# A change to a kernel

A Trainium2 kernel in raw Bass for eight cores. Each change is traced through the code before it is run; then its result is given, and at the end why.

## The inputs

From the reference program:

~~~python
D_MODEL = 1024
BATCH = 1
SEQ = 512
DEPTH = 1
N_MEM = 256
EPS = 1e-6
ATTN_HEADS = 8
ATTN_KV_HEADS = 2
ATTN_HEAD_DIM = 64
WINDOW = 128
ATTN_BLOCK = 128
REL_BUCKETS = 32
REL_MAX_DIST = 128
DN_HEADS = 8
DN_KEY_DIM = 64
DN_VALUE_DIM = 64
DN_CONV = 5
DN_CHUNK = 64
MEM_HEADS = 4
MEM_HEAD_DIM = 128
D_FF = 2816
FFN_CONV = 3
N_BRANCH = 3
ATTN_Q = ATTN_HEADS * ATTN_HEAD_DIM
ATTN_KV = ATTN_KV_HEADS * ATTN_HEAD_DIM
DN_QK = DN_HEADS * DN_KEY_DIM
DN_V = DN_HEADS * DN_VALUE_DIM
MEM_Q = MEM_HEADS * MEM_HEAD_DIM
IN_SPLITS = (ATTN_Q, ATTN_KV, ATTN_KV, DN_QK, DN_QK, DN_V, DN_V, 2 * DN_HEADS, 2 * DN_HEADS, MEM_Q, N_BRANCH * D_MODEL)
D_IN = sum(IN_SPLITS)
kernel_name = "hybrid_gated_swa_deltanet_memory_encoder"
_drawn_inputs = setup_inputs
def setup_inputs(seed: int = 0) -> dict:
    key = jax.random.key(seed)
    ks = jax.random.split(key, 26)
    f32 = jnp.float32
    L = DEPTH
    def nrm(k, shape, scale):
        return jax.random.normal(k, shape, f32) * scale
    def gain(k, shape):
        return 1.0 + 0.05 * jax.random.normal(k, shape, f32)
    dt = jnp.exp(jax.random.uniform(ks[9], (L, 2, DN_HEADS), f32, math.log(1e-3), math.log(1e-1)))
    return {
        "x": nrm(ks[0], (BATCH, SEQ, D_MODEL), 1.0),
        "mem": nrm(ks[1], (BATCH, N_MEM, D_MODEL), 1.0),
        "rel_bias_table": nrm(ks[2], (REL_BUCKETS, ATTN_HEADS), 0.5),
        "norm_mix_g": gain(ks[3], (L, D_MODEL)),
        "w_in": nrm(ks[4], (L, D_MODEL, D_IN), D_MODEL ** -0.5),
        "attn_q_norm_g": gain(ks[5], (L, ATTN_HEAD_DIM)),
        "attn_k_norm_g": gain(ks[6], (L, ATTN_HEAD_DIM)),
        "attn_sink": nrm(ks[7], (L, ATTN_HEADS), 1.0),
        "dn_conv_w": nrm(ks[8], (L, DN_CONV, 2 * DN_QK + DN_V), DN_CONV ** -0.5),
        "dn_a_log": jnp.log(jax.random.uniform(ks[10], (L, 2, DN_HEADS), f32, 1.0, 16.0)),
        "dn_dt_bias": dt + jnp.log(-jnp.expm1(-dt)),
        "dn_out_norm_g": gain(ks[11], (L, DN_VALUE_DIM)),
        "mem_norm_g": gain(ks[12], (L, D_MODEL)),
        "mem_w_kv": nrm(ks[13], (L, D_MODEL, 2 * MEM_Q), D_MODEL ** -0.5),
        "mem_q_norm_g": gain(ks[14], (L, MEM_HEAD_DIM)),
        "mem_k_norm_g": gain(ks[15], (L, MEM_HEAD_DIM)),
        "w_br_attn": nrm(ks[16], (L, ATTN_Q, D_MODEL), ATTN_Q ** -0.5),
        "w_br_dn": nrm(ks[17], (L, DN_V, D_MODEL), DN_V ** -0.5),
        "w_br_mem": nrm(ks[18], (L, MEM_Q, D_MODEL), MEM_Q ** -0.5),
        "w_out": nrm(ks[19], (L, D_MODEL, D_MODEL), D_MODEL ** -0.5),
        "norm_ffn_g": gain(ks[20], (L, D_MODEL)),
        "ffn_w_up": nrm(ks[21], (L, D_MODEL, 2 * D_FF), D_MODEL ** -0.5),
        "ffn_conv_w": nrm(ks[22], (L, FFN_CONV, 2 * D_FF), FFN_CONV ** -0.5),
        "ffn_conv_b": nrm(ks[23], (L, 2 * D_FF), 0.01),
        "ffn_w_down": nrm(ks[24], (L, D_FF, D_MODEL), D_FF ** -0.5),
    }
def setup_inputs(seed=0):
    import zlib
    import numpy as np
    out = dict(_drawn_inputs(seed))
    spreads = {}
    factors = {'attn_q_norm_g': 8.0,
     'attn_k_norm_g': 8.0,
     'attn_sink': 8.0,
     'dn_out_norm_g': 15.179,
     'mem_norm_g': 8.0,
     'mem_q_norm_g': 8.0,
     'mem_k_norm_g': 8.0,
     'ffn_conv_b': 30.087,
     'rel_bias_table': 8.0,
     'norm_ffn_g': 6.062}
    for name, (base, spread) in spreads.items():
        noise = np.random.default_rng([zlib.crc32(name.encode()), seed]).standard_normal(out[name].shape)
        drawn = base * np.exp(spread * noise) if base else spread * noise
        out[name] = __import__('jax').numpy.asarray(drawn.astype(out[name].dtype))
    for name, factor in factors.items():
        out[name] = (out[name] * factor).astype(out[name].dtype)
    return out
~~~

## The kernel

This version passes the check below. Parts that the changes do not touch are left out, as marked.

~~~python
import numpy as np
import concourse.bass as bass
from concourse import mybir
from contextlib import ExitStack
CORES = 8
D, SEQ, P = 1024, 512, 128
KT = D // P
N_MEM = 256
MT = N_MEM // P
D_FF = 2816
EPS = 1e-6
AH, AKV, AD = 8, 2, 64
WINDOW, BUCKETS, MAX_DIST = 128, 32, 128
DH, DK = 8, 64
TAPS, CHUNK = 5, 64
# ... lines 16 to 27 left out
OWN = SEQ // CORES
T = OWN + 2
HALF = T // 2
HALO = TAPS // 2
PIECE = CHUNK + 2 * HALO
OTHERS = CORES - 1
OWN_W = T + 2 * HALO
XW = 548
# ... lines 36 to 38 left out
OWN_COLS = OWN_W
# ... lines 40 to 46 left out
X_COL = [0] + [OWN_W + P * t for t in range(XT - 1)]
X_N = [OWN_W] + [P] * (XT - 2) + [XW - OWN_W - P * (XT - 2)]
# ... lines 49 to 51 left out
RAW_N, HI_N = 5, 3
RAW_MORE, HI_MORE = (4, 3, 5), (3, 0, 2)
# ... lines 54 to 58 left out
def places(core):
    ahead = [(OWN * j + 1, 1) for j in range(core + 1, CORES)]
    before = [(OWN * j - 1, 0) for j in range(core)]
# ... lines 62 to 66 left out
def core_constants(core):
# ... lines 68 to 76 left out
    parts = {"ident": np.eye(P), "exchange": np.pad(np.eye(T)[::-1], ((0, P - T), (0, 0)))}
    upto, after, incl, strict = [], [], [], []
# ... lines 79 to 105 left out
    key = OWN * core - 1 - WINDOW + np.arange(KEYS)
# ... lines 107 to 118 left out
    at = 0
# ... lines 120 to 131 left out
def product_units(key):
    kind = key[0]
    if kind == "dn":
        return [("w_in", 0, KT, [(C_DN + DN_W + key[1] * P, P)])]
    if kind == "dq":
        return [("w_in", 0, KT, [(C_DN + key[1] * P, P)])]
    if kind == "akv":
        return [("w_in", 4 * i, 4, [(C_AKV, 2 * ATTN_KV)]) for i in range(2)]
    if kind in ("aq", "mq", "z"):
        return [("w_in", 2 * i, 2, [({"aq": C_AQ, "mq": C_MQ, "z": C_DZ}[kind], 512)]) for i in range(4)]
    if kind == "gate":
        return [("w_in", 2 * i, 2, [(C_GATE + (0, 2, 1)[key[1]] * D + 512 * key[2], 512)]) for i in range(4)]
    if kind == "mkv":
        return [("mem_w_kv", 2 * i, 2, [(512 * key[1], 512)]) for i in range(4)]
    if kind == "by":
        return [(("w_br_attn", "w_br_mem", "w_br_dn")[key[1]], 2 * i, 2, [(512 * key[2], 512)]) for i in range(2)]
    if kind == "wout":
        return [("w_out", 2 * i, 2, [(512 * key[1], 512)]) for i in range(4)]
    if kind == "up":
        return [("ffn_w_up", 2 * i, 2, [(256 * key[1], 256), (D_FF + 256 * key[1], 256)]) for i in range(4)]
# ... lines 152 to 157 stand in the diff
           "mqT": 1, "mkT": 2, "mscore": 2, "mtrans": 2, "mout": 1, "decs": 1, "dec": 1, "levw": 1, "levy": 1, "uw": 1, "mn": 1,
           "chain": 2, "scanv": 1, "scans": 1, "zT": 1, "oT": 1, "mgT": 1, "h2T": 1, "upT": 1}
PRODUCTS = ("dn", "dq", "bap", "akv", "aq", "mkv", "mq", "z", "gate", "by", "wout", "up", "down")
POOL_SCALES = 3
SQUARES = 4
# ... lines 163 to 165 left out
KEEP_CLOCK = {"levw": 1, "levy": 1, "uw": 1, "mn": 1, "decs": 1, "attn_p": 2, "mtrans": 2, "mkT": 2, "aT": 2, "attn_o": 3, "mout": 3, "zT": 2, "oT": 4}
PARTS = {kind: 2 for kind in ("aq", "mq", "z", "gate", "by", "mkv")}
def pieces(*key):
    return [("piece", key, i, part) for i in range(max(1, len(product_units(key)))) for part in range(PARTS.get(key[0], 1))]
def slot_stages(s):
    units = [(s, hb) for hb in range(2)]
    stages = [[("decs",) + u for u in units], [("dec",) + u for u in units], [("levw",) + u + (0,) for u in units]]
    for l in range(1, LEVELS):
        stages += [[("levw",) + u + (l,) for u in units], [("levy",) + u + (l,) for u in units]]
    return stages + [[("uw",) + u for u in units]] + ([[("mn",) + u for u in units]] if s >= 2 else [])
# ... lines 176 to 187 left out
def walk_order():
# ... lines 189 to 199 left out
    first = pieces("mkv", 0)
# ... lines 201 to 213 left out
    first = next(i for i, stage in enumerate(lane) if ("mn", 5, 1) in stage) + 1
    for k, st in enumerate([("state0",)] + [("chain", k) for k in range(1, OTHERS)]):
# ... lines 216 to 220 left out
    for st in lane:
# ... lines 222 to 230 left out
    merge, first, second = pieces("by", 2, 1), pieces("wout", 0), pieces("wout", 1)
# ... lines 232 to 241 left out
ORDER = walk_order()
G_FIRST, D_FIRST, U_FIRST, NTH, UNITS, LAST_USE, UNIT_DONE = {}, {}, {}, {}, [], [], []
G_AT, D_AT, USED_AT = 0, 0, 0
for PLACE, STEP in enumerate(ORDER):
    NTH[STEP] = sum(o[0] == STEP[0] for o in ORDER[:PLACE])
    D_FIRST[STEP] = D_AT
    D_AT += D_FILLS.get(STEP[0], 0)
    if STEP[0] == "piece":
        KEY, PART = STEP[1], STEP[2:]
        if PART == (0, 0):
            G_FIRST[KEY], U_FIRST[KEY] = G_AT, len(UNITS)
            G_AT += G_FILLS.get(KEY[0], 1)
        if product_units(KEY) and PART[1] == PARTS.get(KEY[0], 1) - 1:
            UNITS.append(product_units(KEY)[PART[0]])
            LAST_USE.append(PLACE)
            if STEP == pieces(*KEY)[-1]:
                UNIT_DONE.append(("g_full", G_FIRST[KEY] + G_FILLS.get(KEY[0], 1)))
            else:
                USED_AT += 1
                UNIT_DONE.append(("unit_used", USED_AT))
def ends_unit(st):
# ... lines 263 to 291 stand in the diff
        SPLIT_AT = max(SPLIT_AT, LAST_USE[BEFORE])
    else:
        SPLIT_AT = max(SPLIT_AT + 1, ORDER.index(AREAS_FREE[2 if NUMBER >= HI_SINCE[2] else 0]))
    if NUMBER >= U_FIRST[("up", 0)] + UP_SPLIT_EARLY and NUMBER not in BY_POOL:
        SPLIT_AT = max(SPLIT_AT, ORDER.index(("h2T", 1)))
    SPLITS[SPLIT_AT].append(NUMBER)
def encoder_layer(nc, W, out, stop=None):
    F, R = mybir.dt.float32, mybir.dt.float32r
    ALU, ACT, AX = mybir.AluOpType, mybir.ActivationFunctionType, mybir.AxisListType
    X = AX.X
    order = ORDER if stop is None else ORDER[:stop]
    n_units = sum(map(ends_unit, order))
    ctx = ExitStack()
    with ctx:
# ... lines 306 to 308 left out
        def place(name, shape, offset, dt=F):
# ... lines 310 to 313 left out
        def after(name, shape, dt=F):
            return place(name, shape, at_end[0], dt)
        def signal(name):
            return ctx.enter_context(nc.semaphore(name))
        cst = place("cst", [P, N_CONST], 0)
        par = after("par", [P, N_PARAM])
        ring0 = at_end[0]
        raw = after("raw", [P, RAW_N, UNIT])
# ... lines 322 to 328 stand in the diff
        mq_n = after("mq_n", [P, MEM_Q])
        st_x = after("st_x", [P, 16])
        st_a = after("st_a", [P, 16])
        st_d = after("st_d", [P, TILES + 1, DH])
# ... lines 333 to 352 left out
        hT_hi = place("hT_hi", [P, KT, XW], l0, R)
        hT_lo = after("hT_lo", [P, KT, XW], R)
# ... lines 355 to 397 left out
        memT_hi = after("memT_hi", [P, KT, N_MEM], R)
        memT_lo = after("memT_lo", [P, KT, N_MEM], R)
        assert early_end <= bias0
        g_mem = after("g_mem", [P, D])
        hkey_hi = after("hkey_hi", [P, KT, 2, P], R)
        hkey_lo = after("hkey_lo", [P, KT, 2, P], R)
        bias = place("bias", [T, AH, KEYS], bias0)
        sc = after("sc", [T, 4, KEYS])
        pT = after("pT", [P, 3, 4, T])
        mkT = after("mkT", [P, MH, N_MEM])
        mqT = after("mqT", [P, MH, T])
# ... lines 409 to 418 stand in the diff
        w_lo_more = place("w_lo_more", [P, RAW_MORE[0], UNIT], bias0, R)
        w_hi_more = after("w_hi_more", [P, HI_MORE[0], UNIT], R)
        assert at_end[0] <= room_end
        at_end[0] = here
# ... lines 423 to 425 left out
        w_lo_chain = place("w_lo_chain", [P, RAW_MORE[1], UNIT], mn_end - RAW_MORE[1] * UNIT * 4, R)
# ... lines 427 to 431 left out
        m_hi = after("m_hi", [P, KT, T], R)
        m_lo = after("m_lo", [P, KT, T], R)
        h2_hi = after("h2_hi", [P, KT, T], R)
        h2_lo = after("h2_lo", [P, KT, T], R)
# ... lines 436 to 440 left out
        gb = [ctx.enter_context(nc.psum_tensor(f"g_bank{i}", [P, 512], F)) for i in range(G_N)]
        db = [ctx.enter_context(nc.psum_tensor(f"d_bank{i}", [P, 512], F)) for i in range(D_N)]
        bias_rows = nc.dram_tensor("bias_rows", (AH, BIAS_N), F)
        def const(name, rows=slice(0, P), cols=None):
# ... lines 445 to 452 left out
        def param(name, i=0, n=1, rows=slice(0, P)):
            return par[rows, PARAM_COLS[name] + i:PARAM_COLS[name] + i + n]
        g_full, d_full = signal("g_full"), signal("d_full")
        g_free = [signal(f"g_free{i}") for i in range(G_N)]
        d_free = [signal(f"d_free{i}") for i in range(D_N)]
        raw_loaded = [signal(f"raw_loaded{i}") for i in range(RAW_N + sum(RAW_MORE))]
        hi_made, lo_made, unit_used = signal("hi_made"), signal("lo_made"), signal("unit_used")
        pool_hi_made, pool_lo_made = signal("pool_hi_made"), signal("pool_lo_made")
        act_step, dve_step, pool_step, pe_step = (signal(n) for n in ("act_step", "dve_step", "pool_step", "pe_step"))
        x_in = [signal(f"x_in{t}") for t in range(XT)]
        ident_in, gmix_in, params_in, consts_in, mem_in, gmem_in, ba_in, table_in, bias_out, bias_in, xo_in, gffn_in, stored = (signal(n) for n in (
            "ident_in", "gmix_in", "params_in", "consts_in", "mem_in", "gmem_in", "ba_in", "table_in", "bias_out", "bias_in", "xo_in", "gffn_in", "stored"))
        table_ready, ss_made, var_made, sqrt_made, x_scaled, m_scaled, part_hi, hown_made = (signal(n) for n in (
            "table_ready", "ss_made", "var_made", "sqrt_made", "x_scaled", "m_scaled", "part_hi", "hown_made"))
        hkey_made = signal("hkey_made")
        tap_made, dn_silu, ba_rounded, ba_split, sp_made, softplus_made, beta_made, slots_made = (signal(n) for n in (
            "tap_made", "dn_silu", "ba_rounded", "ba_split", "sp_made", "softplus_made", "beta_made", "slots_made"))
        dn_inverse, dn_scaled, a_scaled, mk_scaled, mq_scaled, bias_masked, keys_scaled, keys_squared = (signal(n) for n in (
# ... lines 471 to 478 stand in the diff
        ROOTS = {st: i for i, st in enumerate(st for st in ORDER if st[0] in ("xn", "mxn", "dnnorm", "anorm", "mqnorm", "osum", "x2norm") or st == ("mknorm", 1))}
        ROOT_SS = {st: i for i, st in enumerate(st for st in ORDER if st[0] in ("xn", "mxn"))}
        HI_AT, hi_count = {}, 0
        for st in ORDER:
# ... lines 483 to 489 stand in the diff
            return ap.rearrange("p (h d) -> p h d", d=64)
        def unit_no(s, hb):
            return 2 * (s % 2) + hb
        def of_nth(st):
# ... lines 494 to 503 left out
        def raw_of(u):
            return in_ring(RAW_PLACE[u][0], raw, raw_more, raw_chain, raw_late)
        def lo_of(u):
            return in_ring(RAW_PLACE[u][0], w_lo, w_lo_more, w_lo_chain, w_lo_late)
# ... lines 508 to 511 left out
        def wait_for_unit(engine, u):
            slot, _, nth = RAW_PLACE[u]
            engine.wait_ge(raw_loaded[slot], 16 * nth)
            before = HI_PLACE[u][1]
# ... lines 516 to 521 left out
        def by_rows(unit, u):
            return unit.rearrange("p (k c) -> p k c", k=UNITS[u][2])
# ... lines 524 to 528 left out
        def decay_of(kind, s, hb, rows=slice(0, P)):
# ... lines 530 to 532 left out
        def _(sync):
# ... lines 534 to 540 left out
            def load_unit(u):
                slot, before, _ = RAW_PLACE[u]
# ... lines 543 to 548 left out
                sync.dma_start(raw_of(u), W["stream"][u]).then_inc(raw_loaded[slot], 16)
# ... lines 550 to 562 left out
            for st in order:
# ... lines 564 to 567 left out
                if st == pieces("mkv", 1)[-1]:
                    sync.wait_ge(bias_out, 16)
                    sync.wait_ge(g_full, G_FIRST[st[1]] + MT)
                    band = bass.AP(tensor=bias_rows, offset=0, ap=[[1, T], [BIAS_N, AH], [1, KEYS]])
                    sync.dma_start(bias[:], band).then_inc(bias_in, 16)
                if st == ("oT",):
                    sync.wait_ge(o_scaled, 1)
                    sync.dma_start(xo[:], W["xs"][0, HALO:HALO + T, :]).then_inc(xo_in, 16)
# ... lines 576 to 587 left out
        def _(pe):
            mm = nc.tensor.matmul
# ... lines 590 to 607 left out
            def transposes(f, sources, perm, rows):
                bank = d_claim(f)
                keep_clock(bank)
                for i, src in enumerate(sources):
                    last = nc.tensor.transpose(bank[:, i * rows:(i + 1) * rows], src, perm)
                last.then_inc(d_full, 1)
            ident66 = const("ident", slice(0, T), (0, T))
            exchange = const("exchange", slice(0, T))
            def product_piece(key, i, part_):
                kind, units = key[0], product_units(key)
                fg, f_count, parts = G_FIRST[key], G_FILLS.get(key[0], 1), PARTS.get(key[0], 1)
                first, final = (i, part_) == (0, 0), (i, part_) == (max(1, len(units)) - 1, parts - 1)
                banks = [g_claim(fg + b) if first else gb[(fg + b) % G_N] for b in range(f_count)]
                if kind == "bap":
                    pe.wait_ge(ba_split, 1)
                    for k in range(KT):
                        for n, (w, x_) in enumerate(((ba_hi, hT_hi), (ba_hi, hT_lo), (ba_lo, hT_hi))):
                            for b in range(2):
                                last = mm(banks[b][0:4 * DH, 0:BANK_W], w[:, k, :], x_[:, k, b * BANK_W:(b + 1) * BANK_W],
                                          start=(k == 0 and n == 0), stop=(k == KT - 1 and n == 2))
                    last.then_inc(g_full, 2)
# ... lines 629 to 634 stand in the diff
                for k in mine:
                    kt = k0 + k
                    for n in range(3):
                        start, stop = first and k == 0 and n == 0, final and k == nk - 1 and n == 2
                        w, part = ((hi, 0), (hi, 1), (lo, 0))[n]
                        if kind in ("dn", "dq"):
                            x_ = (hT_hi, hT_lo)[part]
                            width = BANK_W if kind == "dn" else DQ_W
                            for b in range(f_count):
                                last = mm(banks[b][:, 0:width], w[:, k, :], x_[:, kt, b * BANK_W:b * BANK_W + width], start=start, stop=stop)
                            continue
                        if kind == "akv":
                            beside, x_ = (hkey_hi, hkey_lo)[part][:, kt], (hT_hi, hT_lo)[part][:, kt, :]
                            for b, src in enumerate((beside[:, 0, :], x_[:, HALO:HALO + P], beside[:, 1, :])):
                                last = mm(banks[b][:, 0:2 * ATTN_KV], src, w[:, k, :], start=start, stop=stop)
                            continue
                        if kind == "mkv":
                            x_ = (memT_hi, memT_lo)[part]
# ... lines 653 to 663 stand in the diff
                        else:
                            rows, src = T, (act_hi, act_lo)[part][:, kt, :]
                        for b in range(f_count):
                            last = mm(banks[b][0:rows, :], src, w[:, k, 512 * b:512 * b + 512], start=start, stop=stop)
                if final:
                    last.then_inc(g_full, f_count)
                elif part_ == parts - 1:
                    last.then_inc(unit_used, 1)
            def ready_for(key):
# ... lines 673 to 682 left out
                elif kind in ("aq", "mq", "z", "gate"):
                    pe.wait_ge(hown_made, 1)
                elif kind == "by":
                    evacuated((D_FIRST[("attn_o", 1)], D_FIRST[("mout",)], D_FIRST[("oT",)])[key[1]])
            def decs(s, hb):
# ... lines 688 to 691 left out
                mm(bank[:, 0:HB * CHUNK], slot_mask("after", s), dec[:, b, 0].rearrange("p h c -> p (h c)"), start=True, stop=True).then_inc(d_full, 1)
# ... lines 693 to 812 left out
            def scans(s, hb):
                f, b = D_FIRST[st], unit_no(s, hb)
                bank = d_claim(f)
                pe.wait_ge(vn_made, of_nth(st) + 1)
# ... lines 817 to 829 left out
            for st in order:
# ... lines 831 to 848 left out
                elif kind == "bias_a":
# ... lines 850 to 853 left out
                    mm(bank[0:AH, 0:BIAS_N], btab[0:BUCKETS + 1, :], const("pick", slice(0, BUCKETS + 1)), start=True, stop=True).then_inc(d_full, 1)
# ... lines 855 to 878 left out
                elif kind == "nat":
# ... lines 880 to 882 left out
                    src = dqs if j == 2 else dns
# ... lines 884 to 903 left out
                elif kind == "attn_s":
# ... lines 905 to 907 left out
                    for i in range(4):
# ... lines 909 to 911 left out
                        mm(bank[0:T, 0:KEYS], aqT[r, h // 2, :], akT[r, g, :], start=True, stop=True).then_inc(d_full, 1)
# ... lines 913 to 983 left out
                elif kind == "oT":
                    bank = d_claim(f)
                    for c in range(4):
                        pe.wait_ge(o_scaled, c // 2 + 1)
                        last = nc.tensor.transpose(bank[:, c * P:(c + 1) * P], o_nat[:, c * P:(c + 1) * P], const("ident"))
                    last.then_inc(d_full, 1)
                elif kind == "mgT":
                    j = a[0]
                    pe.wait_ge(m_merged, j + 1)
                    transposes(f, [merged[:, (4 * j + i) * P:(4 * j + i + 1) * P] for i in range(4)], ident66, T)
                elif kind == "h2T":
                    j = a[0]
                    pe.wait_ge(x2_scaled, j + 1)
# ... lines 997 to 1002 left out
        def _(act):
            steps = [0]
            copy, activation = nc.scalar.copy, nc.scalar.activation
# ... lines 1006 to 1009 left out
            def splits(place_):
                for u in SPLITS[place_]:
# ... lines 1012 to 1014 left out
                    copy(hi_of(u), raw_of(u)).then_inc(hi_made, 1)
            def filled(f):
                act.wait_ge(d_full, f + 1)
                return db[f % D_N]
            def g_filled(f):
                act.wait_ge(g_full, f + 1)
# ... lines 1021 to 1024 left out
            def free(ins, f):
                ins.then_inc(d_free[f % D_N], 1)
            def g_done(ins, f):
                ins.then_inc(g_free[f % G_N], 1)
            def silu_of(c):
                if c < 8:
# ... lines 1031 to 1033 left out
                    src = dnc[:, c % 3, :]
# ... lines 1035 to 1042 left out
            def product_out(key):
                kind = key[0]
                fg = G_FIRST[key]
                if kind in ("dn", "dq"):
# ... lines 1047 to 1050 left out
                    if kind == "dn":
                        if c >= 3:
                            act.wait_ge(dn_silu, c - 2)
                        for b in range(2):
                            bank = g_filled(fg + b)
                            activation(dnc[:, c % 3, b * BANK_W:b * BANK_W + CONV_W], bank[:, HALO:HALO + CONV_W], ACT.Identity, scale=wcol).then_inc(tap_made, 1)
                    else:
                        activation(dqc[:, key[1], 0:DQ_W - 2 * HALO], g_filled(fg)[:, HALO:DQ_W - HALO], ACT.Identity, scale=wcol).then_inc(tap_made, 1)
# ... lines 1059 to 1062 left out
                elif kind == "bap":
                    banks = [g_filled(fg + b)[0:4 * DH, :] for b in range(2)]
# ... lines 1065 to 1079 left out
                elif kind == "gate":
                    _, b, h = key
# ... lines 1082 to 1094 left out
                elif kind == "up":
                    if key[1] >= 2:
                        act.wait_ge(d_full, D_FIRST[("upT", key[1] - 2)] + 1)
                    if key[1] == 0:
                        act.wait_ge(x2_rooted, 1)
                    g_done(activation(u_n[:, key[1] % 2, :], g_filled(fg)[0:T, :], ACT.Identity, scale=st_x[0:T, 8:9]), fg)
            for place_, st in enumerate(order):
# ... lines 1102 to 1115 left out
                elif kind == "x":
                    for j in range(2):
                        src = filled(f + j)[:, :].rearrange("p (k n) -> p k n", k=4)[:, :, 0:X_N[a[0]]]
                        copy(hT_hi[:, 4 * j:4 * j + 4, X_COL[a[0]]:X_COL[a[0]] + X_N[a[0]]], src).then_inc(part_hi, 1)
                elif kind == "mx":
                    for j in range(2):
                        src = filled(f + j)[:, :].rearrange("p (k n) -> p k n", k=4)
                        copy(memT_hi[:, 4 * j:4 * j + 4, P * a[0]:P * a[0] + P], src).then_inc(part_hi, 1)
                elif kind == "bias_a":
                    free(copy(bT[0:AH, :], filled(f)[0:AH, 0:BIAS_N]), f)
                    act.wait_ge(ba_in, 16)
                    copy(ba_hi[:], w_ba[:]).then_inc(ba_rounded, 1)
# ... lines 1128 to 1155 left out
                elif kind == "kT":
                    for c in range(4):
                        free(copy(kT[:, c, 1:TILES, :], filled(f + c)[:, :].rearrange("p (t n) -> p t n", n=P)), f + c)
                    free(copy(kT[:, :, 0, :], filled(f + 4)[:, :].rearrange("p (c n) -> p c n", n=P)), f + 4)
                elif kind == "qT":
                    free(copy(qT[:], filled(f)[:, :].rearrange("p (c n) -> p c n", n=P)), f)
                elif kind == "aT":
                    free(activation(aqT[:], filled(f)[:, 0:4 * T].rearrange("p (c n) -> p c n", n=T), ACT.Identity, scale=param("aq")), f)
                    for g in range(AKV):
                        free(activation(akT[:, g, :], filled(f + 1 + g)[:, 0:KEYS], ACT.Identity, scale=param("ak")), f + 1 + g)
# ... lines 1166 to 1169 left out
                    for i in range(4):
                        ins = activation(sc[:, i, :], sc[:, i, :], ACT.Exp, bias=st_s[0:T, 2, i:i + 1], accum_out=st_s[0:T, 4, i:i + 1])
                    ins.then_inc(attn_exp, 1)
                elif kind == "attn_p":
                    for kg, (c0, n) in enumerate(KEY_GROUPS):
# ... lines 1175 to 1181 stand in the diff
                elif kind == "mqT":
                    free(activation(mqT[:], filled(f)[:, 0:4 * T].rearrange("p (c n) -> p c n", n=T), ACT.Identity, scale=param("mq")), f)
                elif kind == "mscore":
                    act.wait_ge(mem_max, 1)
                    for j in range(2):
                        bank = filled(f + j)
                        for i in range(2):
                            h = 2 * j + i
                            ins = activation(msc[:, h, :], bank[0:T, i * N_MEM:(i + 1) * N_MEM], ACT.Exp, bias=st_s[0:T, 6, h:h + 1], accum_out=st_s[0:T, 7, h:h + 1])
                        free(ins, f + j)
                elif kind == "mtrans":
# ... lines 1193 to 1199 stand in the diff
                elif kind == "levw":
                    if a[2]:
# ... lines 1202 to 1210 stand in the diff
                elif kind == "h2T":
                    k4 = slice(4 * a[0], 4 * a[0] + 4)
                    copy(h2_hi[:, k4, :], filled(f)[:, 0:4 * T].rearrange("p (c q) -> p c q", q=T)).then_inc(part_hi, 1)
                elif kind == "upT":
# ... lines 1215 to 1218 left out
                    for i in range(4):
                        w = 4 * c + i
                        ins = activation(u_c[:, c % 2, i, :], bank[:, i * T + 1:i * T + 1 + OWN], ACT.Identity, bias=param("ffn_bias", w),
                                         scale=param("ffn_conv", 4 * UP_BLOCKS + w))
# ... lines 1223 to 1227 left out
                elif kind == "upH":
                    c = a[0]
                    act.wait_ge(glu_made, c + 1)
                    copy(act_hi[:, 2 * c:2 * c + 2, 1:1 + OWN], u_c[:, c % 2, 2:4, :]).then_inc(fhi_made, 1)
                splits(place_)
        @block.vector
        def _(dve):
# ... lines 1235 to 1240 left out
            def splits(place_):
                for u in SPLITS[place_]:
                    if u >= n_units or u in BY_POOL:
                        continue
                    dve.wait_ge(hi_made, SPLIT_NTH[u])
                    v.tensor_tensor(lo_of(u), raw_of(u), hi_of(u).bitcast(F), ALU.subtract).then_inc(lo_made, 1)
            def filled(f):
                dve.wait_ge(d_full, f + 1)
                return db[f % D_N]
            def g_filled(f):
                dve.wait_ge(g_full, f + 1)
# ... lines 1252 to 1256 left out
            def free(ins, f):
                ins.then_inc(d_free[f % D_N], 1)
            def wide(ap, n=64):
                return ap.unsqueeze(len(ap.shape)).to_broadcast(list(ap.shape) + [n])
            def mean(stat, n_mean):
                v.tensor_scalar(stat, stat, 1.0 / n_mean, EPS, ALU.mult, ALU.add).then_inc(var_made, 1)
# ... lines 1263 to 1275 left out
            def squares(dst, src, d, room_):
                rows, width = src.shape[0], src.shape[1]
                link(v.tensor_tensor(room_[0:rows, 0:width], src, src, ALU.mult))
                link(v.tensor_reduce(dst, room_[0:rows, 0:width].rearrange("p (h d) -> p h d", d=d), X, ALU.add))
            def low_part(dst, bank, hi, n, scale=None):
                dve.wait_ge(part_hi, n + 1)
                if scale is None:
                    return v.tensor_tensor(dst, bank, hi.bitcast(F), ALU.subtract)
                return v.scalar_tensor_tensor(dst, bank, scale, hi.bitcast(F), ALU.mult, ALU.subtract)
            def product_out(key):
# ... lines 1286 to 1298 left out
                elif kind == "by":
                    _, b, h = key
                    fy = g_filled(fg)
                    gate = ("gate", b, h)
# ... lines 1303 to 1305 left out
                    if b == 0:
                        v.scalar_tensor_tensor(m_, t_, 1.0, fy[0:T, :], ALU.add, ALU.mult).then_inc(g_free[fg % G_N], 1)
                    else:
                        v.scalar_tensor_tensor(t_, t_, 1.0, fy[0:T, :], ALU.add, ALU.mult).then_inc(g_free[fg % G_N], 1)
# ... lines 1310 to 1312 left out
                        else:
                            dve.wait_ge(m_summed, h + 1)
                        v.tensor_tensor(m_, m_, t_, ALU.add).then_inc(m_summed if b == 1 else m_merged, 1)
                elif kind == "wout":
# ... lines 1317 to 1323 left out
                    v.tensor_tensor(xn[:, cc], x2[:, cc], g_ffn[:, cc], ALU.mult).then_inc(x2_scaled, 1)
                elif kind == "down":
                    for h in range(2):
                        cc = slice(512 * h, 512 * h + 512)
                        v.tensor_tensor(x2[:, cc], x2[:, cc], g_filled(fg + h)[0:T, :], ALU.add).then_inc(out_made, 1)
            v.memset(btab[BUCKETS:BUCKETS + 1, :], NEG).then_inc(table_ready, 1)
            for place_, st in enumerate(order):
# ... lines 1331 to 1350 left out
                elif kind == "x":
                    for j in range(2):
                        src = filled(f + j)[:, :].rearrange("p (k n) -> p k n", k=4)[:, :, 0:X_N[a[0]]]
                        at = (slice(None), slice(4 * j, 4 * j + 4), slice(X_COL[a[0]], X_COL[a[0]] + X_N[a[0]]))
                        free(low_part(hT_lo[at], src, hT_hi[at], HI_AT[st] + j), f + j)
                elif kind == "mx":
                    for j in range(2):
                        src = filled(f + j)[:, :].rearrange("p (k n) -> p k n", k=4)
                        at = (slice(None), slice(4 * j, 4 * j + 4), slice(P * a[0], P * a[0] + P))
                        free(low_part(memT_lo[at], src, memT_hi[at], HI_AT[st] + j), f + j)
                elif kind == "bias_a":
                    dve.wait_ge(ba_rounded, 1)
                    v.tensor_tensor(ba_lo[:], w_ba[:], ba_hi[:].bitcast(F), ALU.subtract).then_inc(ba_split, 1)
                elif kind == "gates_s":
# ... lines 1365 to 1367 left out
                    v.tensor_tensor(sp[:, 0], ba[:, :, 16:32], dt, ALU.add).then_inc(sp_made, 1)
# ... lines 1369 to 1442 left out
                elif kind == "attn_s":
# ... lines 1444 to 1448 left out
                    for i in range(4):
                        free(v.tensor_tensor(sc[:, i, :], filled(f + i)[0:T, 0:KEYS], bias[:, 4 * g + i, :], ALU.add), f + i)
                elif kind == "attn_m":
                    g, fs = a[0], D_FIRST[("attn_s", a[0])]
                    sink = param("sink", 4 * g, 4, slice(0, T))
# ... lines 1454 to 1458 left out
                    v.tensor_tensor(st_s[0:T, 3, :], sink, st_s[0:T, 2, :], ALU.add).then_inc(attn_max, 1)
                elif kind == "attn_d":
                    dve.wait_ge(attn_exp, a[0] + 1)
                    link(v.tensor_tensor(st_s[0:T, 4, :], st_s[0:T, 4, :], st_s[0:T, 5, :], ALU.add))
                    link(v.reciprocal(st_s[0:T, 4, :], st_s[0:T, 4, :]))
# ... lines 1464 to 1473 stand in the diff
                        ins = v.tensor_reduce(st_s[0:T, 0, h2], filled(f + j)[0:T, :].rearrange("p (h m) -> p h m", h=2), X, ALU.max)
                    link(ins)
                    v.tensor_scalar(st_s[0:T, 6, :], st_s[0:T, 0, :], -1.0, None, ALU.mult).then_inc(mem_max, 1)
                elif kind == "mscale":
                    f = D_FIRST[("mscore",)]
                    evacuated(f + 1)
                    link(v.reciprocal(st_s[0:T, 7, :], st_s[0:T, 7, :]))
# ... lines 1481 to 1488 stand in the diff
                    bank = filled(f)
                    dve.wait_ge(em_made, of_nth(st) + 1)
                    if s < 2:
                        v.tensor_tensor(at_[:, b], heads(bank[:, 256:512]), dec[:, b, 0], ALU.mult)
                    free(v.tensor_tensor(nn[:, b], heads(bank[:, 0:256]), dec[:, b, 1], ALU.mult), f)
                elif kind == "levw":
                    s, hb, l = a
                    b = unit_no(s, hb)
                    if l == 0:
# ... lines 1498 to 1500 left out
                        free(v.tensor_tensor(yx[:, b, 1], eye, heads(filled(f)[:, 0:HB * CHUNK]), ALU.subtract), f)
# ... lines 1502 to 1541 left out
                elif kind == "scanv":
# ... lines 1543 to 1548 left out
                    v.tensor_tensor(vn[:, hb], nm[:, b, 0], vn[:, hb], ALU.subtract).then_inc(vn_made, 1)
                    if s:
                        dve.wait_ge(o_added, 2 * (s - 1) + hb + 1)
                    free(v.tensor_tensor(o1[:, hb], heads(bank[:, 256:512]), wide(decay_of(0, s, hb)), ALU.mult), f)
                elif kind == "scans":
                    s, hb = a
                    bank = filled(f)
                    if s == 1:
                        dve.wait_ge(o_added, 2 + hb + 1)
# ... lines 1558 to 1570 left out
                    v.tensor_tensor(o1[:, hb], o1[:, hb], heads(bank[:, 0:256]), ALU.add)
                    mine = S[:, :, 2 * hb:2 * hb + 2, :]
                    free(v.tensor_tensor(mine, mine, bank[:, 256:512].rearrange("p (d i c) -> p d i c", d=2, i=2), ALU.add), f)
                elif kind == "osum":
                    inverse_root(st_o[:], DK)
                    for hb in range(2):
                        x3 = heads(o_nat[:, 256 * hb:256 * hb + 256])
                        v.tensor_tensor(x3, x3, wide(st_o[:, HB * hb:HB * hb + HB]), ALU.mult).then_inc(o_scaled, 1)
                elif kind == "oT":
                    src = filled(f)[:, :].rearrange("p (c a n) -> p c a n", c=4, a=2)[:, :, :, 0:HALF]
# ... lines 1581 to 1590 stand in the diff
                elif kind == "h2T":
                    k4 = slice(4 * a[0], 4 * a[0] + 4)
                    free(low_part(h2_lo[:, k4, :], filled(f)[:, 0:4 * T].rearrange("p (c q) -> p c q", q=T), h2_hi[:, k4, :], HI_AT[st]), f)
                elif kind == "x2norm":
                    dve.wait_ge(ss_made, len(ROOT_SS) + 2)
                    link(v.tensor_tensor(st_x[0:T, 8:9], st_x[0:T, 8:9], st_x[0:T, 9:10], ALU.add))
                    inverse_root(st_x[0:T, 8:9], D)
                    v.tensor_tensor(st_x[0:T, 8:9], st_x[0:T, 8:9], const("valid", slice(0, T)), ALU.mult).then_inc(x2_rooted, 1)
                elif kind == "upT":
# ... lines 1600 to 1602 left out
                    for i in range(4):
                        y = u_c[:, c % 2, i, :]
                        ins = v.scalar_tensor_tensor(y, bank[:, i * T:i * T + OWN], param("ffn_conv", 4 * c + i), y, ALU.mult, ALU.add)
# ... lines 1606 to 1618 left out
                elif kind == "upH":
# ... lines 1620 to 1624 left out
                    v.tensor_tensor(act_lo[:, 2 * c:2 * c + 2, 1:1 + OWN], uv, act_hi[:, 2 * c:2 * c + 2, 1:1 + OWN].bitcast(F), ALU.subtract).then_inc(f_split, 1)
                splits(place_)
        @block.gpsimd
        def _(pool):
            g_ = nc.gpsimd
            steps = [0]
            before = {}
# ... lines 1632 to 1635 left out
            def say(ins, made):
                before[made.name] = before.get(made.name, 0) + 1
                ins.then_inc(made, 1)
                pool.wait_ge(made, before[made.name])
# ... lines 1640 to 1643 left out
            def add_output(s, hb):
# ... lines 1645 to 1647 left out
                if s == 0:
                    say(g_.tensor_copy(dst, o1[:, hb]), o_added)
                else:
                    say(g_.tensor_tensor(dst, dst, o1[:, hb], ALU.add), o_added)
            def splits(place_):
                for u in SPLITS[place_]:
                    if u < n_units and u in BY_POOL:
                        wait_for_unit(pool, u)
                        say(g_.tensor_copy(hi_of(u), raw_of(u)), pool_hi_made)
                        g_.tensor_tensor(lo_of(u), raw_of(u), hi_of(u).bitcast(F), ALU.subtract).then_inc(pool_lo_made, 1)
            g_.memset(dns[:, :, FREE_COL:CW], 0.0)
            say(g_.memset(baT[:, FREE_COL:CW], 0.0), pads_zero)
            for place_, st in enumerate(order):
                kind, a = st[0], st[1:]
                f = D_FIRST[st]
                if kind == "hown":
                    for t in range(2):
                        for j in range(2):
# ... lines 1666 to 1672 stand in the diff
                            fx = D_FIRST[("x", t)] + j
                            pool.wait_ge(d_free[fx % D_N], fx // D_N + 1)
                    for src, dst in ((hT_hi, hkey_hi), (hT_lo, hkey_lo)):
                        for n, j in enumerate((6, 1)):
                            for side in range(2):
                                c0 = piece_column(j + side) + HALO
                                ins = g_.tensor_copy(dst[:, :, n, CHUNK * side:CHUNK * side + CHUNK], src[:, :, c0:c0 + CHUNK])
                    say(ins, hkey_made)
                elif kind == "nat":
                    if a[0] == 0 and a[1] < SQUARES:
                        pool.wait_ge(d_free[f % D_N], f // D_N + 1)
                        keys = dn_nat[:, a[1], :]
                        say(g_.tensor_tensor(key_squares[:, a[1], :], keys, keys, ALU.mult), keys_squared)
# ... lines 1686 to 1747 left out
                elif kind == "x2norm":
                    pool.wait_ge(m_merged, 2)
# ... lines 1750 to 1766 left out
def parameter_columns(i):
# ... lines 1768 to 1775 left out
    parts = [columns(i["dn_conv_w"]), columns(i["mem_q_norm_g"]), columns(i["mem_k_norm_g"])] + [columns(t) for t in twice]
    parts += [by_block(i["ffn_conv_w"]), by_block(i["ffn_conv_b"])] + [everywhere(i[n]) for n in ("dn_a_log", "dn_dt_bias", "attn_sink")]
    return np.ascontiguousarray(np.concatenate(parts, axis=1))
def weight_stream(i):
    out = np.empty((len(UNITS), P, UNIT), np.float32)
    for u, (name, k0, nk, cols) in enumerate(UNITS):
# ... lines 1782 to 1802 left out
~~~

## The check

Each version is built for the chip and then run in the instruction-level simulator with its race detector on. The run must end, and the outputs must be finite and agree with the reference within bounds. A version can fail by a data race, a semaphore race, a deadlock, NaN or inf, wrong values, a read of memory that it has not written, or a refusal by the build. The simulator fills memory that was never written with NaN and refuses most reads of bytes that still belong to an earlier tile. The race detector takes semaphore waits and drains, with what follows from them, as order. Queue order serves between TensorE's matmuls and transposes, except in the row-tile case below; on another engine it does not order a compute instruction's write after an earlier compute instruction's read, whatever the distance. It also counts as data races, when nothing orders them, two engines on one PSUM bank and 32-partition quadrant, reads included; two matmuls from different row tiles of one tiling mode into one bank and quadrant; and two Pool instructions in which different Q7 cores both read or both write the same 16 partitions, the cores being counted from each operand's start partition. A wait on an engine's compute instruction covers its earlier compute instructions. Most reads of SBUF or PSUM bytes last written under another tensor's name are refused, padding included.

## Change 1, to the kernel above

~~~diff
--- before.py
+++ after.py
@@ -152,6 +152,7 @@
     if kind == "down":
         return [("ffn_w_down", i, 1, [(0, D)]) for i in range(FT)]
     return []
+WHOLE_KINDS = ("aq", "mq", "z", "gate", "by")
 G_N, D_N = 4, 4
 G_FILLS = {"dn": 2, "bap": 2, "akv": 3, "mkv": 2, "down": 2}
 D_FILLS = {"x": 2, "mx": 2, "baT": 1, "gates_b": 1, "nat": 1, "kT": 5, "qT": 1, "bias_a": 1, "aT": 3, "attn_s": 4, "attn_p": 3, "attn_o": 1,
@@ -263,29 +264,30 @@
     return st[0] == "piece" and bool(product_units(st[1])) and st[3] == PARTS.get(st[1][0], 1) - 1
 def units_before(step):
     return sum(ends_unit(o) for o in ORDER[:ORDER.index(step)])
-def ring_places(n, *more):
-    queue, out, places_ = [(i, None, 0) for i in range(n)], [], n
-    for u in range(len(UNITS)):
+def ring_places(n, *more, units=range(len(UNITS))):
+    queue, out, places_ = [(i, None, 0) for i in range(n)], {}, n
+    for u in units:
         for since, added in more:
             if u == since:
                 queue = [(places_ + i, None, 0) for i in range(added)] + queue
                 places_ += added
         slot, before, nth = queue.pop(0)
-        out.append((slot, before, nth + 1))
+        out[u] = (slot, before, nth + 1)
         queue.append((slot, u, nth + 1))
     return out
+WHOLE = {U_FIRST[key] + i for key in U_FIRST if key[0] in WHOLE_KINDS for i in range(len(product_units(key)))}
 AREAS_FREE = (max((("attn_o", 1), ("mout",)), key=ORDER.index), ("chain", OTHERS - 1), ("uw", 1, 1))
 RAW_SINCE = [units_before(st) + RAW_N + sum(RAW_MORE[:n]) for n, st in enumerate(AREAS_FREE)]
 HI_SINCE = [units_before(st) + HI_N + sum(HI_MORE[:n]) for n, st in enumerate(AREAS_FREE)]
 RAW_PLACE = ring_places(RAW_N, *zip(RAW_SINCE, RAW_MORE))
-HI_PLACE = ring_places(HI_N, *((since, n) for since, n in zip(HI_SINCE, HI_MORE) if n))
+HI_PLACE = ring_places(HI_N, *((since, n) for since, n in zip(HI_SINCE, HI_MORE) if n), units=[u for u in range(len(UNITS)) if u not in WHOLE])
 UP0 = U_FIRST[("up", 0)]
 BY_POOL = {U_FIRST[("wout", 0)] + u for u in POOL_TAIL} | set(range(UP0 + POOL_FROM, len(UNITS) - POOL_END, POOL_EVERY))
 SPLIT_NTH = [sum((w in BY_POOL) == (u in BY_POOL) for w in range(u)) + 1 for u in range(len(UNITS))]
 SPLITS = {PLACE: [] for PLACE in range(-1, len(ORDER))}
 SPLIT_AT = -1
 FIRST_SPLITS = [ORDER.index(("x", t)) for t in (2, 3, 4)]
-for NUMBER, (_, BEFORE, _) in enumerate(HI_PLACE):
+for NUMBER, (_, BEFORE, _) in HI_PLACE.items():
     if NUMBER < len(FIRST_SPLITS):
         SPLIT_AT = FIRST_SPLITS[NUMBER]
     elif BEFORE is not None:
@@ -322,7 +324,7 @@
         w_lo = place("w_lo", [P, RAW_N, UNIT], ring0, R)
         w_hi = after("w_hi", [P, HI_N, UNIT], R)
         hown_hi = after("hown_hi", [P, KT, OWN_COLS], R)
-        hown_lo = after("hown_lo", [P, KT, OWN_COLS], R)
+        hown = after("hown", [P, KT, OWN_COLS])
         merged0 = at_end[0]
         merged = after("merged", [T, D])
         aq_n = place("aq_n", [P, ATTN_Q], merged0)
@@ -409,10 +411,8 @@
         msc = after("msc", [T, MH, N_MEM])
         mpT = after("mpT", [P, MT, MH, T])
         room_end = at_end[0]
-        y_hi = after("y_hi", [P, 3, 4, T], R)
-        y_lo = after("y_lo", [P, 3, 4, T], R)
+        y_ = after("y_", [P, 3, 4, T])
         zT = after("zT", [P, 4, T])
-        yd = after("yd", [P, 4, T])
         tg = after("tg", [T, 2, 512])
         here = at_end[0]
         raw_more = place("raw_more", [P, RAW_MORE[0], UNIT], bias0)
@@ -471,8 +471,8 @@
             "dn_inverse", "dn_scaled", "a_scaled", "mk_scaled", "mq_scaled", "bias_masked", "keys_scaled", "keys_squared"))
         attn_max, attn_exp, attn_scaled, mem_max, mem_scaled = (signal(n) for n in ("attn_max", "attn_exp", "attn_scaled", "mem_max", "mem_scaled"))
         b_made, em_made, nm_made, kk_made, egl_made, state_made = (signal(n) for n in ("b_made", "em_made", "nm_made", "kk_made", "egl_made", "state_made"))
-        vn_made, o_added, o_scaled, o_gated, m_summed, m_merged, x2_scaled, x2_rooted = (signal(n) for n in (
-            "vn_made", "o_added", "o_scaled", "o_gated", "m_summed", "m_merged", "x2_scaled", "x2_rooted"))
+        vn_made, o_added, o_scaled, m_summed, m_merged, x2_scaled, x2_rooted = (signal(n) for n in (
+            "vn_made", "o_added", "o_scaled", "m_summed", "m_merged", "x2_scaled", "x2_rooted"))
         ua_made, conv_made, silu_made, glu_made, fhi_made, f_split, edges_zero, pads_zero, out_made = (signal(n) for n in (
             "ua_made", "conv_made", "silu_made", "glu_made", "fhi_made", "f_split", "edges_zero", "pads_zero", "out_made"))
         SIG = {"g_full": g_full, "unit_used": unit_used}
@@ -483,7 +483,7 @@
             if st[0] in ("x", "mx"):
                 HI_AT[st] = hi_count
                 hi_count += 2
-            elif st[0] in ("attn_o", "mout", "oT", "mgT", "h2T"):
+            elif st[0] in ("mgT", "h2T"):
                 HI_AT[st] = hi_count
                 hi_count += 1
         def heads(ap):
@@ -629,6 +629,19 @@
                     return
                 u = U_FIRST[key] + i
                 _, k0, nk, _ = units[i]
+                if kind in WHOLE_KINDS:
+                    slot, _, nth = RAW_PLACE[u]
+                    pe.wait_ge(raw_loaded[slot], 16 * nth)
+                    w = by_rows(raw_of(u), u)
+                    for k in range(nk * part_ // parts, nk * (part_ + 1) // parts):
+                        kt = k0 + k
+                        src = y_[:, key[1], kt, :] if kind == "by" else hown[:, kt, HALO:HALO + T]
+                        last = mm(banks[0][0:T, :], src, w[:, k, :], start=first and kt == 0, stop=final and k == nk - 1)
+                    if final:
+                        last.then_inc(g_full, 1)
+                    elif part_ == parts - 1:
+                        last.then_inc(unit_used, 1)
+                    return
                 pe.wait_ge(pool_lo_made if u in BY_POOL else lo_made, SPLIT_NTH[u])
                 hi, lo = by_rows(hi_of(u), u), by_rows(lo_of(u), u)
                 mine = range(nk * part_ // parts, nk * (part_ + 1) // parts)
@@ -653,11 +666,7 @@
                             for b in range(MT):
                                 last = mm(banks[b][:, :], x_[:, kt, b * P:(b + 1) * P], w[:, k, :], start=start, stop=stop)
                             continue
-                        if kind in ("aq", "mq", "gate", "z"):
-                            rows, src = T, (hown_hi, hown_lo)[part][:, kt, HALO:HALO + T]
-                        elif kind == "by":
-                            rows, src = T, (y_hi, y_lo)[part][:, key[1], kt, :]
-                        elif kind == "wout":
+                        if kind == "wout":
                             rows, src = T, (m_hi, m_lo)[part][:, kt, :]
                         elif kind == "up":
                             rows, src = T, (h2_hi, h2_lo)[part][:, kt, :]
@@ -1175,7 +1184,7 @@
                         free(copy(pT[0:n, kg].rearrange("p i q -> p (i q)"), filled(f + kg)[0:n, 0:4 * T]), f + kg)
                 elif kind == "attn_o":
                     g = a[0]
-                    copy(y_hi[:, 0, 2 * g:2 * g + 2, :], filled(f)[:, 0:2 * T].rearrange("p (i q) -> p i q", i=2)).then_inc(part_hi, 1)
+                    free(copy(y_[:, 0, 2 * g:2 * g + 2, :], filled(f)[:, 0:2 * T].rearrange("p (i q) -> p i q", i=2)), f)
                 elif kind == "mkT":
                     for j in range(2):
                         free(activation(mkT[:, 2 * j:2 * j + 2, :], filled(f + j)[:, :].rearrange("p (h m) -> p h m", h=2), ACT.Identity, scale=param("mk")), f + j)
@@ -1193,7 +1202,7 @@
                     for m in range(MT):
                         free(copy(mpT[:, m].rearrange("p h q -> p (h q)"), filled(f + m)[:, 0:4 * T]), f + m)
                 elif kind == "mout":
-                    copy(y_hi[:, 1], filled(f)[:, 0:4 * T].rearrange("p (c q) -> p c q", q=T)).then_inc(part_hi, 1)
+                    free(copy(y_[:, 1], filled(f)[:, 0:4 * T].rearrange("p (c q) -> p c q", q=T)), f)
                 elif kind == "decs":
                     b = unit_no(*a)
                     free(activation(dec[:, b, 0].rearrange("p h c -> p (h c)"), filled(f)[:, 0:HB * CHUNK], ACT.Exp), f)
@@ -1202,9 +1211,6 @@
                         free(copy(wx[:, unit_no(a[0], a[1])].rearrange("p h c -> p (h c)"), filled(f)[:, 0:HB * CHUNK]), f)
                 elif kind == "zT":
                     free(copy(zT[:], filled(f)[:, 0:4 * T].rearrange("p (c q) -> p c q", q=T)), f)
-                elif kind == "oT":
-                    act.wait_ge(o_gated, 1)
-                    copy(y_hi[:, 2], yd[:]).then_inc(part_hi, 1)
                 elif kind == "mgT":
                     k4 = slice(4 * a[0], 4 * a[0] + 4)
                     nc.scalar.mul(m_hi[:, k4, :], filled(f)[:, 0:4 * T].rearrange("p (c q) -> p c q", q=T), 0.5).then_inc(part_hi, 1)
@@ -1464,10 +1470,6 @@
                     for i in range(4):
                         ins = v.tensor_scalar(sc[:, i, :], sc[:, i, :], st_s[0:T, 4, i:i + 1], None, ALU.mult)
                     ins.then_inc(attn_scaled, 1)
-                elif kind == "attn_o":
-                    g = a[0]
-                    at = (slice(None), 0, slice(2 * g, 2 * g + 2), slice(None))
-                    free(low_part(y_lo[at], filled(f)[:, 0:2 * T].rearrange("p (i q) -> p i q", i=2), y_hi[at], HI_AT[st]), f)
                 elif kind == "mscore":
                     for j in range(2):
                         h2 = slice(2 * j, 2 * j + 2)
@@ -1481,8 +1483,6 @@
                     for h in range(MH):
                         ins = v.tensor_scalar(msc[:, h, :], msc[:, h, :], st_s[0:T, 7, h:h + 1], None, ALU.mult)
                     ins.then_inc(mem_scaled, 1)
-                elif kind == "mout":
-                    free(low_part(y_lo[:, 1], filled(f)[:, 0:4 * T].rearrange("p (c q) -> p c q", q=T), y_hi[:, 1], HI_AT[st]), f)
                 elif kind == "dec":
                     s, hb = a
                     b = unit_no(s, hb)
@@ -1581,10 +1581,8 @@
                     evacuated(D_FIRST[("zT",)])
                     for h in range(2):
                         at = (slice(None), slice(None), slice(HALF * h, HALF * h + HALF))
-                        ins = v.scalar_tensor_tensor(yd[at], src[:, :, h, :], param("do"), zT[at], ALU.mult, ALU.mult)
-                    ins.then_inc(o_gated, 1)
-                    dve.wait_ge(o_gated, 1)
-                    free(low_part(y_lo[:, 2], yd[:], y_hi[:, 2], HI_AT[st]), f)
+                        ins = v.scalar_tensor_tensor(y_[:, 2][at], src[:, :, h, :], param("do"), zT[at], ALU.mult, ALU.mult)
+                    free(ins, f)
                 elif kind == "mgT":
                     k4 = slice(4 * a[0], 4 * a[0] + 4)
                     free(low_part(m_lo[:, k4, :], filled(f)[:, 0:4 * T].rearrange("p (c q) -> p c q", q=T), m_hi[:, k4, :], HI_AT[st], 0.5), f)
@@ -1666,7 +1664,7 @@
                             fx = D_FIRST[("x", t)] + j
                             pool.wait_ge(d_free[fx % D_N], fx // D_N + 1)
                     g_.tensor_copy(hown_hi[:], hT_hi[:, :, 0:OWN_COLS])
-                    say(g_.tensor_copy(hown_lo[:], hT_lo[:, :, 0:OWN_COLS]), hown_made)
+                    say(g_.tensor_tensor(hown[:], hT_hi[:, :, 0:OWN_COLS].bitcast(F), hT_lo[:, :, 0:OWN_COLS].bitcast(F), ALU.add), hown_made)
                 elif kind == "hkey":
                     for t in range(2, XT):
                         for j in range(2):
~~~

### Trace

1. The diff, in its order.
 - `WHOLE_KINDS` names aq, mq, z, gate and by.
 - `ring_places` takes `units=` and returns a dict. `WHOLE` is the set of unit numbers of those kinds. `HI_PLACE` omits them; `RAW_PLACE` keeps all units.
 - The split-placement loop walks `HI_PLACE.items()`.
 - `hown_lo` (R) becomes `hown` (F), same size.
 - `y_hi`, `y_lo` and `yd` become one F tensor `y_`.
 - `o_gated` goes, and `HI_AT` drops attn_o, mout and oT.
 - PE gets a branch with a single fp32 matmul per k for whole kinds; the old aq/mq/gate/z and by operands go.
 - ACT writes `y_` for attn_o and mout and frees the bank itself; its oT step goes.
 - DVE loses attn_o and mout low parts, and writes `y_[:, 2]` at oT, freeing there.
 - Pool writes `hown` as `hT_hi + hT_lo`.

2. Space and build. `hown` takes exactly the bytes of `hown_lo`. `y_` is 3*4*66*4 = 3168 bytes per partition, where two such tensors and `yd` (1056 bytes) stood, so the layout shrinks by 4224 bytes. The removed names `y_hi`, `y_lo`, `yd`, `o_gated` and `hown_lo` have no remaining printed use. Dict indexing by unit number serves `RAW_PLACE[u]` and `HI_PLACE[u][1]` alike.

3. Does PE read raw bytes under the right name? The branch waits `pe.wait_ge(raw_loaded[slot], 16 * nth)` and reads `raw_of(u)`, which the DMA `sync.dma_start(raw_of(u), W["stream"][u])` wrote under the same name. `w_lo` sits on `ring0` too, but no split writes it for a whole unit, since `SPLITS` is filled from `HI_PLACE` only. The full count of 16 per load is what the Trainium skill's DMA page requires before data counts as landed. Reloading a slot depends on lines 543 to 548, which are left out; the printed branch still increments `unit_used` at the last part of a unit, or `g_full` at the final one, in accord with `UNIT_DONE`.

4. Start and stop flags. For a whole unit of kind aq: units 0..3 with nk = 2, parts = 2. Unit 0 part 0 runs k = 0 with kt = 0 and `first` true, so start is set once. Unit 3 part 1 runs k = 1, `final` is true and k == nk-1, so stop. Middle unit 1 part 0: kt = 2, neither flag. For by, units are (2i, 2) for i = 0, 1, so kt covers 0..3 of `y_`. One bank, one g_full increment, matching `G_FILLS.get(..., 1)` = 1.

5. Is `hown` written before its read? Pool computes it after waiting `d_free` for x fills, then `say` increments `hown_made`; PE waits `hown_made` at 1. Both inputs lie in SBUF as fp32, legal for Pool. The copy to `hown_hi` has no printed reader and is harmless.

6. `part_hi` numbering. ACT no longer increments it at attn_o, mout or oT, and `HI_AT` no longer counts those steps. Before: those three kinds counted too; after: x and mx count 2 each, mgT and h2T 1 each, and ACT increments exactly those. `low_part` waits n + 1, so this count agrees.

7. `y_` ordering. ACT writes slots 0 and 1 and increments `d_free`; DVE writes slot 2 and increments `d_free` on the second of its two instructions. PE's `evacuated(...)` for by waits on those fills: attn_o 1, mout, oT. A wait on the later ACT or DVE instruction covers the earlier ones of that engine, which includes attn_o 0 and the first half of oT. Bank release moved to the sole reader in each case.

8. The split semaphores are next. The counting line is unchanged: `SPLIT_NTH = [sum((w in BY_POOL) == (u in BY_POOL) for w in range(u)) + 1 for u in range(len(UNITS))]`. It runs w over every unit below u, the whole ones included. No whole unit belongs to `BY_POOL`, which holds wout and later units only. So each whole unit below a non-Pool u still adds one.

9. Who increments? ACT: `copy(hi_of(u), raw_of(u)).then_inc(hi_made, 1)` inside `for u in SPLITS[place_]`. DVE: `...then_inc(lo_made, 1)` inside the same kind of loop. `SPLITS[SPLIT_AT].append(NUMBER)` now runs only for `HI_PLACE` keys, so whole units give no increment of either. The new PE branch increments neither. Could another line make up the difference? The printed lines increment `hi_made` and `lo_made` only at these two places.

10. By hand. Take an order where n non-Pool split units precede the first whole unit. For the last of them, `SPLIT_NTH` = n and `hi_made` reaches n: the wait passes. After one whole product such as aq (4 units), the next split unit has `SPLIT_NTH` = n + 4 + 1. Before DVE's wait for that unit, ACT has made at most n + 1 increments for it, and ACT can run ahead only through later split units. Over the whole kernel the total number of `hi_made` increments is the number of non-Pool split units, N.

11. Could ACT's run-ahead satisfy that? The last non-Pool split unit waits for N + |whole units below it|. Whole units number 4 (aq) + 4 (mq) + 4 (z) + 6 gates times 4 = 24 + 6 by times 2 = 12, so 48 if all gate and by keys are in the order. N + 48 exceeds N, so that wait can never be met whatever ACT does. Earlier ones may stall too, or pass late on a later unit's increment, but none can rescue the last.

12. Does a non-Pool split unit follow whole ones at all? The merge `pieces("by", 2, 1)` feeds `merged`, then mgT, then wout, x2, h2T and up. The line `if NUMBER >= U_FIRST[("up", 0)] + UP_SPLIT_EARLY and NUMBER not in BY_POOL` treats up units split outside Pool, and `len(UNITS) - POOL_END` limits the Pool's range. The exact constants are left out, yet down and up units outside `BY_POOL` are what DVE's split loop serves at the end. The PE wait `pe.wait_ge(pool_lo_made if u in BY_POOL else lo_made, SPLIT_NTH[u])` has the same inflated number for them.

13. Pool's own count: for u in `BY_POOL` the sum covers only Pool members, none whole, so `pool_lo_made` stays right.

14. The hi ring: `if u == since` may never match where `since` is a whole unit, as those are skipped. Then extra slots are not added, or later ones take lower indices; that costs room only. Lines 516 to 521 are left out. This gives no failure earlier than the wait.

15. Weighing. Memory orders, names, flags and `part_hi` close. The waits on `hi_made` and `lo_made` demand increments for units no longer split, so DVE, and PE behind it, stop for ever at a split unit behind the whole ones, and the output is never stored. The stall is certain on every schedule. The forecast is a hang.

Verdict before the run: it deadlocks (chance of passing: 3 in 100).

### Result

The version deadlocked.

~~~text
DeadlockException: Deadlock detected!
simulate(): machine quiescent with 10 timeline(s) still parked — deadlock:
  Core 0: SP waits for PE, PE waits for PL, PL waits for DVE, DVE waits for ACT, ACT waits for SP.
  Core 0: SP is stuck at I-211 (DMACopy, kernel.py:549): unit_used (Sem129) is 1 and must be >= 2. PE I-1333 (Matmult, kernel.py:639) would add 1, but comes 83 instructions after I-1230, where PE is stuck; 98 more instructions would add to it.
  Core 0: PE is stuck at I-1230 (EventSemaphore, just before kernel.py:612): dn_scaled (Sem172) is 0 and must be >= 1. PL I-7520 (TensorTensor, kernel.py:1690) would add 1, but comes 2 instructions after I-7516, where PL is stuck; 1 more instruction would add to it.
  Core 0: PL is stuck at I-7516 (TensorTensor, kernel.py:1690): dn_inverse (Sem171) is 0 and must be >= 1. DVE I-6496 (Reciprocal, kernel.py:1271) would add 1, but comes 13 instructions after I-6474, where DVE is stuck; 1 more instruction would add to it.
  Core 0: DVE is stuck at I-6474 (TensorTensor, kernel.py:1252): hi_made (Sem127) is 14 and must be >= 23. ACT I-5510 (TensorCopy, kernel.py:1024) would add 1, but comes 1 instruction after I-5509, where ACT is stuck; 65 mor
~~~

## Trying a fix

Two faults meet. Steps 8 to 11 found the first: `SPLIT_NTH` counts whole units. DVE waits for `hi_made` 23, so for unit 22, but 8 whole units lie below it; 15 is right. The second is placement: `hi_made` is 14, and ACT stands one instruction before its 15th copy, waiting for SP. The hi ring of 3 skips whole units, so unit 22 follows unit 11 and is split there. Its raw slot, likely unit 17's, comes free far later. SP waits for `unit_used` 2, likely the first whole unit, behind PE's `dn_scaled` wait, which needs DVE through Pool. Correcting the count alone leaves that cycle. `SPLITS` must also respect the raw predecessor and added raw areas; the placement loop serves every splitting engine. The message is cut in ACT's line.

~~~diff
--- before.py
+++ after.py
@@ -284,5 +284,5 @@
 UP0 = U_FIRST[("up", 0)]
 BY_POOL = {U_FIRST[("wout", 0)] + u for u in POOL_TAIL} | set(range(UP0 + POOL_FROM, len(UNITS) - POOL_END, POOL_EVERY))
-SPLIT_NTH = [sum((w in BY_POOL) == (u in BY_POOL) for w in range(u)) + 1 for u in range(len(UNITS))]
+SPLIT_NTH = [sum(w in HI_PLACE and (w in BY_POOL) == (u in BY_POOL) for w in range(u)) + 1 for u in range(len(UNITS))]
 SPLITS = {PLACE: [] for PLACE in range(-1, len(ORDER))}
 SPLIT_AT = -1
@@ -295,4 +295,7 @@
     else:
         SPLIT_AT = max(SPLIT_AT + 1, ORDER.index(AREAS_FREE[2 if NUMBER >= HI_SINCE[2] else 0]))
+    SPLIT_AT = max([SPLIT_AT] + [ORDER.index(st) for st, since in zip(AREAS_FREE, RAW_SINCE) if NUMBER >= since])
+    if RAW_PLACE[NUMBER][1] is not None:
+        SPLIT_AT = max(SPLIT_AT, LAST_USE[RAW_PLACE[NUMBER][1]])
     if NUMBER >= U_FIRST[("up", 0)] + UP_SPLIT_EARLY and NUMBER not in BY_POOL:
         SPLIT_AT = max(SPLIT_AT, ORDER.index(("h2T", 1)))
~~~

Each wait now counts only splits that happen, and no engine meets a split in its program before the step that frees its raw slot. Space is unchanged. The left-out load code may still order SP differently, and a skipped entry of `HI_SINCE` can leave the hi ring shorter or shift an added slot. Neither should break order, so passing is likely, with a hidden race as the remaining danger. Chance of passing: 72 in 100.

The patched version passed the check.

The run confirms both hunks together, in simulation and not on a chip; neither was tested alone. The patch cures the fault and keeps the whole change. It gives up only splits ahead of a freed raw slot. "8 whole units lie below it" and "unit 22 follows unit 11" rest on the left-out unit order, though stated as fact. The message is cut in DVE's line, not in ACT's: ACT's own line is not printed, and its wait for SP is read from the cycle line. `if u == since` could still be mended: a whole `since` adds no slots.

## Why change 1 failed

A wait is met only by increments that do not themselves stand behind that wait. The rule comes from the code and the message, and it asks two things here: an ordinal counts only the splits that are made, and the step that frees a split's raw slot must not depend on work that stands behind that split in an engine's program. Placing the split no earlier than that step, as the patch does, is enough.

Before the change every unit was split, so a count over all lower units was the true one. Both rings held every unit, and the hi ring, with fewer slots at the start, reused a slot after a later unit than the raw ring did. A split placed by the hi ring's predecessor therefore also stood behind the use that its load waited for. On a chip these same waits would hang as well; this follows from the code.

The trace in hindsight. The outcome was reached by half of the cause. Steps 8 to 11 found the inflated count. ACT still has 1 + 65 increments to add, so 80 in all; if all 48 whole units precede the last such split, it would want 128, as step 11 argued. But `hi_made` is 14, below even the right 15, so the reported stall is not one of count alone.

Step 14 is false at "This gives no failure earlier than the wait": skipping whole units in the ring also lets a split be placed before its load can happen, and that closes the printed cycle. Step 15 names only missing increments and omits SP's wait. Step 3 rested on left-out lines for the reload, just before the `sync.dma_start` where SP stands. Step 12 rested on left-out constants. The patched version passed with the count and the placement both mended.

To carry over. When some units leave one of two rings that share a numbering, recount every ordinal that sums over all units, and check that the use which frees each remaining split's raw slot does not depend on work placed behind that split.
